# A change to a kernel

A Trainium2 kernel in Tile. Each change is traced through the code before it is run; then its result is given, and at the end why.

## The inputs

From the reference program:

~~~python
D_MODEL = 1024
BATCH = 1
SEQ = 512
DEPTH = 2
N_MIXERS = 4
RMS_EPS = 1e-6
LN_EPS = 1e-5
NEG_INF = -1e30
BIG = 1e9
D_FF = -(-8 * D_MODEL // (3 * 256)) * 256
CONV_WIDTH = 31
NSA_HEAD_DIM = 64
NSA_HEADS = D_MODEL // NSA_HEAD_DIM
NSA_KV_GROUPS = 4
NSA_CMP_BLOCK = 32
NSA_CMP_STRIDE = 16
NSA_SLC_BLOCK = 64
NSA_TOP_N = 16
NSA_LOCAL_BLOCKS = 2
NSA_WINDOW = 512
NSA_Q_CHUNK = 32
NSA_PROJ = NSA_HEADS * NSA_HEAD_DIM + 6 * NSA_KV_GROUPS * NSA_HEAD_DIM + 3 * NSA_HEADS
ROPE_THETA = 500000.0
ROPE_DIMS = NSA_HEAD_DIM // 4
S5_GROUP = 16
S5_STATE = 64
S5_N_GROUPS = D_MODEL // S5_GROUP
POOL_WINDOWS = (2, 4, 8, 16)
POOL_GROUP = D_MODEL // len(POOL_WINDOWS)
kernel_name = 'hybrid_conv_nsa_s5_pool_trunk'
~~~

## The kernel

This version passes the check below. Parts that the changes do not touch are left out, as marked.

~~~python
import math
from contextlib import ExitStack
import numpy as np
import concourse.bass as bass
import concourse.tile as tile
from concourse import mybir
from concourse._compat import with_exitstack
F32 = mybir.dt.float32
F32R = mybir.dt.float32r
BF16 = mybir.dt.bfloat16
I32 = mybir.dt.int32
AF = mybir.ActivationFunctionType
ALU = mybir.AluOpType
AX = mybir.AxisListType
PSUM = bass.MemoryType.PSUM
P = 128
T = 512
D = 1024
NK = 8
FF = 2816
NF = 22
# ... lines 22 to 28 left out
V_NM0, V_NF0, V_NM1, V_NF1 = 0, 8, 16, 24
# ... lines 30 to 69 left out
    9: {"b": "x2 x3 d2 w r7", 4: "N4 N5 x4 x5"},
    10: {"b": "r8 w k2 d4", 2: "m0 h0", 4: "s6789 a0", 7: "t0"},
    11: {"b": "c0 w", 5: "b0 r9 i0"},
    12: {1: "q0 q1 w m0q r10", 5: "yc"},
    13: {1: "q2 q3 w r11 k4", 5: "p0", 6: "p1"},
}
V_BESIDE = (
    (("w r12", "st0", "p2m", "sABCD a1"), ("w sa", "t1", "r13 c1", ""), ("w", "", "", "")),
    (("ga", "w", "s0", "s1 b1"), ("", "s2 s3 w", "gb s4 l", "s5 st1"), ("s6 l", "s7 l", "sc cu", "")))
EVAC_V = ((1, 3), ())
V_BANK = (2, 3, 0, 1)
STK_P = (0,)
FILL = ("tr0 P1.0  P1.1 P1.2  P1.3 P1.4  n4 P1.5+d3  k3+P2.0 n5  P2.1+d5 P2.2  P2.3 P2.4  k5 P2.5  n6 n7+P3.0  "
# ... lines 83 to 101 stand in the diff
TABLES_AT = {8: 0, 9: 1, 10: 2, 11: 3, 12: 4}
ROW_ORDER = {0: (0, 1, 2, 3, 4), NR - 1: (0, 1, 2, 7, 5, 6, 3, 4)}
OUT_N = 256
EDGE = 24
APART = 16
ASIDE = 32
BEFORE_SW = 24
SKEW = 4
def _two_pi_pieces():
    rest, out = 2.0 * math.pi, []
    for _ in range(4):
        e = math.floor(math.log2(rest))
        q = 2.0 ** (e - 4)
        piece = math.floor(rest / q) * q
        out.append(piece)
        rest -= piece
    out.append(float(np.float32(rest)))
    return out
class Ordered:
    def __init__(self, tc, eng, on):
        self.tc, self.eng, self.on = tc, eng, on
    def __getattr__(self, name):
        f = getattr(self.eng, name)
        def g(*a, **kw):
            z = f(*a, **kw)
            return self.tc.keep_in_program_order(z) if self.on[0] else z
# ... lines 128 to 133 left out
def trunk(ctx: ExitStack, tc: tile.TileContext, A, out):
    order = [False]
    nc = Engines(tc, order)
    cst = ctx.enter_context(tc.tile_pool(name="cst", bufs=1))
    ctx.enter_context(tc.tile_pool(name="edge", bufs=1, side="right")).tile([P, EDGE], F32, name="edge")
    xp = ctx.enter_context(tc.tile_pool(name="xp", bufs=1))
    wp = ctx.enter_context(tc.tile_pool(name="wp", bufs=3))
    tp = ctx.enter_context(tc.tile_pool(name="tp", bufs=2))
    hx = [ExitStack()]
    hps = [hx[0].enter_context(tc.tile_pool(name="hp", bufs=1, reuse_waits="tile"))]
    cnt = [0]
    def nm(s):
        cnt[0] += 1
        return f"{s}_{cnt[0]}"
    units = []
    def add(name, i, cols):
        units.append((A[name][i], cols))
# ... lines 151 to 158 left out
    def add_ffn(l):
        for i in range(4):
            add("fw_s", l * 4 + i, 1024)
        n = 2 * (NREG - 2) + NST
# ... lines 163 to 169 left out
    for i in range(4):
        add("nw_s", i, 1024)
    for i in range(4):
        add("nw_k", i, 1024)
    for z in QV_ORDER:
        if z < 8:
            add("nw_q", z, 1024)
        else:
            w = VW[z - 8]
            add(f"nw_v{z - 8}a", 0, 3 * w)
            add(f"nw_v{z - 8}a", 1, 3 * w)
            add(f"nw_v{z - 8}b", 0, 2 * w)
    for i in range(8):
        add("nw_o", i, 1024)
    add_ffn(1)
    raws, split, los = {}, {}, set()
    pin = {}
    def after(a, b):
        if b is not None:
            tc.add_manual_dep(a.ins, b.ins.name, mybir.DependencyInfo(
                mybir.DependencyClass.NoSync, mybir.DependencyReason.DATA), reason="order")
        return a
    state = {"next": 0, "end": 18}
    hold = [False]
    def held(ins):
        return tc.keep_in_program_order(ins) if hold[0] else ins
    def parted(ins):
        return ins if hold[0] == "pe" else held(ins)
    def w_dma(i):
        if i in raws or i >= len(units):
            return
        ap, cols = units[i]
        t = wp.tile([P, 1024], F32, tag="wr", name=f"wr{i}")
        nc.sync.dma_start(t[:, :cols], ap)
        raws[i] = t
    def w_hi(i):
        if i in split or i >= len(units):
            return
        w_dma(i)
        cols = units[i][1]
        hi = wp.tile([P, 1024], F32R, tag="wh", name=f"wh{i}", bufs=2)
        lo = wp.tile([P, 1024], F32R, tag="wl", name=f"wl{i}", bufs=2)
        parted(after(nc.scalar.activation(hi[:, :cols], raws[i][:, :cols], AF.Copy), pin.get(AF)))
        split[i] = (hi, lo)
    def w_lo(i=None):
        i = state["next"] if i is None else i
        if i in los or i not in split:
            return
        cols = units[i][1]
        hi, lo = split[i]
        parted(after(nc.vector.tensor_tensor(lo[:, :cols], raws[i][:, :cols], hi[:, :cols], ALU.subtract), pin.get(ALU)))
        los.add(i)
    def next_w(ahead=True):
        i = state["next"]
        w_hi(i)
        w_lo(i)
        state["next"] += 1
        if ahead and i + 1 < state["end"]:
            w_hi(i + 1)
        for k in range(i, min(i + 4, state["end"])):
            w_dma(k)
        return split[i]
    zb = cst.tile([P, P], BF16, name="zb")
    nc.vector.memset(zb, 0.0)
    dummy = cst.tile([P, 8], F32, name="dummy")
    nc.scalar.activation(dummy[:, :1], zb[:, :1], AF.Copy)
    vec = cst.tile([P, NVEC], F32, name="vec")
    nc.sync.dma_start(vec, A["vec"])
    x = [xp.tile([P, T], F32, tag=f"x{m}", name=f"x{m}") for m in range(NK)]
    for m in range(NK):
# ... lines 240 to 245 left out
    wdw = cb.tile([P, NK * TAPS + EDGE + ASIDE], F32, name="wdw")[:, :NK * TAPS]
# ... lines 247 to 253 left out
    def v(col, n=1):
        return vec[:, col:col + n]
# ... lines 256 to 261 left out
    def mm3(ps, wh, wl, xh, xl, first, last):
        held(nc.tensor.matmul(ps, wh, xh, start=first, stop=False))
        held(nc.tensor.matmul(ps, wh, xl, start=False, stop=False))
        held(nc.tensor.matmul(ps, wl, xh, start=False, stop=last))
# ... lines 266 to 281 left out
    def warm(ps, n, behind=None):
        for _ in range(n):
            after(nc.tensor.matmul(ps.rearrange("p (a b) -> p a b", a=4), zb,
                                   zb[:, None, :].to_broadcast([P, 4, P]), start=True, stop=True), behind)
    hh, hl = [None] * NK, [None] * NK
    def split_x(m, gcol):
        hh[m] = hps[0].tile([P, T], F32R, tag=f"hh{m}", name=nm(f"hh{m}"))
        hl[m] = hps[0].tile([P, T], F32R, tag=f"hl{m}", name=nm(f"hl{m}"))
        g = v(gcol + m)
        held(nc.scalar.activation(hh[m], x[m], AF.Copy, scale=g))
        held(nc.vector.scalar_tensor_tensor(hl[m], x[m], g, hh[m], ALU.mult, ALU.subtract))
    def sum_x(m, acc, eng=None, on_v=False):
        sq = acc if m == 0 else tp.tile([P, T], F32, tag="sq", name=nm("sq"))
        if on_v:
            nc.vector.tensor_tensor(sq, x[m], x[m], ALU.mult)
        else:
            nc.scalar.activation(sq, x[m], AF.Square)
        if m > 0:
            (eng or nc.gpsimd).tensor_tensor(acc, acc, sq, ALU.add)
    def finish_x(m, gcol, acc, eng=None):
        split_x(m, gcol)
        sum_x(m, acc, eng)
    def fin(m):
        return nc.vector if m == NK - 1 else nc.gpsimd
    def new_acc():
        return tp.tile([P, T], F32, tag="acc", name=nm("acc"), bufs=1)
    msq = [None]
    def norm_a(acc, pool, tag):
        ps = pool.tile([P, T], F32, tag=tag, name=nm("ssq"))
        for t in range(4):
            held(nc.tensor.matmul(ps[:, t:t + 1], acc[:, t * P:(t + 1) * P], ones1, start=True, stop=True))
        a = cst.tile([P, 4], F32, tag="ra", name=nm("ra"))
        nc.vector.tensor_scalar(a, ps[:, :4], RMS_EPS, None, ALU.add)
        msq[0] = a
        return rsqrt(cst, a, P, 4, "rs4")
    def norm_b(r, pool, tag):
# ... lines 318 to 321 left out
        R = tp.tile([P, T], F32, tag="Rb", name=nm("Rb"), bufs=1)
        nc.scalar.activation(R, ps2, AF.Copy)
        return R
    def proj_start(pool, tag, xh, xl, hooks=None, pre=None):
        hooks = hooks or {}
        pss = [pool.tile([P, T], F32, tag=tag, name=nm("pp")) for _ in range(4)]
        if pre:
            pre(0)
        for i in range(4):
            wh, wl = next_w()
            for k2 in range(2):
                k = 2 * i + k2
                if pre and k + 1 < NK:
                    pre(k + 1)
                if k == 0 and pre:
                    for w, z in ((wh, xh), (wl, xh), (wh, xl)):
                        for m in range(4):
                            held(nc.tensor.matmul(pss[m], w[:, m * P:(m + 1) * P], z[0], start=w is wh and z is xh,
                                                  stop=False))
                for m in range(4 if k or not pre else 0):
                    c = slice(k2 * T + m * P, k2 * T + (m + 1) * P)
                    mm3(pss[m], wh[:, c], wl[:, c], xh[k], xl[k], k == 0, k == NK - 1)
                    if (k, m) in hooks:
                        hooks[k, m]()
                if k2 == 0:
                    w_lo()
                if k in hooks:
                    hooks[k]()
        return pss
    def proj_tile(pool, tag, xh=None, xl=None, mid=None):
        xh, xl = xh or hh, xl or hl
        ps = pool.tile([P, T], F32, tag=tag, name=nm("pp"))
        wh, wl = next_w()
        for k in range(NK):
            c = slice(k * P, (k + 1) * P)
            mm3(ps, wh[:, c], wl[:, c], xh[k], xl[k], k == 0, k == NK - 1)
            if k == 3:
                w_lo()
                if mid:
                    mid()
        return ps
    def conv_module():
        acc = new_acc()
        with ExitStack() as cx:
            cp = cx.enter_context(tc.tile_pool(name="cp", bufs=1, side="right"))
            ct = cx.enter_context(tc.tile_pool(name="ct", bufs=2, side="right"))
            pa = cx.enter_context(tc.tile_pool(name="pa", bufs=1, space=PSUM))
            px = ExitStack()
            pm = px.enter_context(tc.tile_pool(name="pm", bufs=4, space=PSUM))
            pc = px.enter_context(tc.tile_pool(name="pc", bufs=2, space=PSUM))
            warm(pc.tile([P, T], F32, tag="pc", name="warm"), WARM0)
            u = [cp.tile([P, 32 + T], F32, tag=f"u{i}", name=f"u{i}") for i in range(NK)]
            for i in range(NK):
                nc.gpsimd.memset(u[i][:, :32], 0.0)
            vch = [t[:, 32:] for t in u]
            vt = [None] * NK
            band = {}
            def load_band(j):
                t = cp.tile([P, 320, 16], F32, tag="bd", bufs=BAND_BUFS, name=f"bd{j}")
                for h in range(2):
                    tc.keep_in_program_order(nc.gpsimd.dma_start(t[:, 160 * h:160 * h + 160], A["bands"][j, :, 160 * h:160 * h + 160]))
# ... lines 383 to 390 left out
            pend = [pm.tile([P, T], F32, tag="pm", name=nm("pp")) for _ in range(2)]
            hold[0] = True
            for k in range(NK):
# ... lines 394 to 397 left out
                if k % 2 == 0:
                    wh, wl = next_w(False)
# ... lines 400 to 408 left out
                sq = acc if k == 0 else tp.tile([P, T], F32, tag="sq", name=nm("sq"))
# ... lines 410 to 422 left out
            def norm_1():
                nrm["r"] = norm_a(acc, pa, "pa")
            def norm_2():
                nrm["R"] = norm_b(nrm["r"], pa, "pa")
            pe = tc.keep_in_program_order
            def glu_1(i, pA, pG):
                R = nrm["R"]
# ... lines 430 to 472 left out
                ps = pm.tile([P, n, 64], F32, tag="pm", name=f"cpe{i}")
# ... lines 474 to 483 left out
            def conv_nb(i):
                j = PE_CONV.index(i)
                nb = cp.tile([P, 8, 64], F32, tag="c", bufs=2, name=f"nb{i}")
                pe(nc.gpsimd.tensor_tensor(
                    nb, ph[:, PH_B + 8 * j:PH_B + 8 * j + 8].unsqueeze(2).to_broadcast([P, 8, 64]),
                    sh["sp"][:, None, :].to_broadcast([P, 8, 64]), ALU.subtract))
                sh["g", i] = ups[i][:, :, 4:], nb, SPLIT.get(i, 8)
                sh["v", i] = views()
            def conv_ev(i, ps, g0, n):
                ce, nb, _ = sh["g", i]
                gs = slice(g0, g0 + n)
                pe(nc.vector.tensor_tensor(ce[:, gs], ps, nb[:, gs], ALU.add))
                nc.sync.dma_start(sh["v", i][1][:, gs], ce[:, gs])
                pe(nc.scalar.activation(nb[:, gs], ce[:, gs], AF.Square))
# ... lines 498 to 507 left out
            def ln_shift(i):
                ps = pa.tile([P, T], F32, tag="pa", name="shift")
                pe(nc.tensor.matmul(ps, onesb, vt[i], start=True, stop=True))
                s = ct.tile([P, T], F32, tag="s", name="s", bufs=1)
                pe(nc.scalar.activation(s, ps, AF.Copy, scale=float(D / 128)))
                s2 = cp.tile([P, 8, 64], F32, tag="c", bufs=2, name="s2")[:16]
                pe(nc.scalar.activation(s2, by_phase(ps[:16]), AF.Copy, scale=float(D / 128)))
# ... lines 515 to 519 left out
            def ln_stat(i):
                pe(nc.vector.tensor_tensor(vch[i], vt[i], sh["s"], ALU.subtract))
# ... lines 522 to 524 left out
            def ln_sum(n, q):
                if n == 0:
                    sh["ps"] = pa.tile([P, T], F32, tag="pst", name="lnst", bufs=1)
                for e, z in enumerate((vch[LN_ORDER[n]], q)):
                    r0 = 64 * (n % 2) + 32 * e
                    pe(nc.tensor.matmul(sh["ps"][r0:r0 + 32], onesb[:, :32], z, start=n < 2, stop=n >= NLN - 2))
            def ph_sum(j):
                if j == 0:
                    sh["G"] = pm.tile([P, 8, 64], F32, tag="pm", name="lng")
                ce, q, n = sh["g", PE_CONV[j]]
                for g0 in range(0, 8, n):
                    gs = slice(g0, g0 + n)
                    for e, z in enumerate((ce, q)):
                        r0 = 64 * (j % 2) + 32 * e
                        pe(nc.tensor.matmul(sh["G"][r0:r0 + 32, gs], ph[:, :32], z[:, gs], start=j < 2,
                                            stop=j >= len(PE_CONV) - 2 and g0 + n == 8))
            def ln_tok():
                rows = ct.tile([P, 8, 64], F32, tag="ptap", name="rows", bufs=3)
                pe(nc.scalar.activation(rows, by_phase(sh["ps"]), AF.Copy))
                ps = pm.tile([P, 4, 2, 2, 32], F32, tag="pm", name="lnrt")
# ... lines 545 to 549 left out
            def ln_rows():
                red = ct.tile([P, 64], F32, name="red", bufs=1)
                nc.vector.tensor_reduce(red, sh["G"].rearrange("p g t -> p t g"), AX.X, ALU.add)
                ps = pa.tile([P, 8], F32, tag="pst", name="lnpt", bufs=1)
# ... lines 554 to 567 left out
                for z, tag in ((rs, "pa"), (mr, "pst")):
                    pb = pa.tile([P, T], F32, tag=tag, name=nm("lnb"), bufs=1)
# ... lines 570 to 572 left out
                    out_.append(pb)
# ... lines 574 to 576 left out
            pA = proj_tile(pm, "pm")
            norm_1()
            pG = proj_tile(pm, "pm", mid=norm_2)
            glu_2(0, *glu_1(0, *pend))
            for i in range(2, NK):
                n, c = state["next"], TAPS_AT[i]
                w_hi(n + 1)
                z = glu_1(i - 1, pA, pG)
                w_lo(n + 1)
                glu_2(i - 1, *z)
                if i == 6:
                    ps = [conv_mm(2, 0, 8)]
                    make_band(3)
                    ps.append(conv_mm(3, 0, 8))
                    taps(c[0])
                    ln_shift(LN_ORDER[0])
                elif i == 7:
# ... lines 594 to 599 left out
                pA = proj_tile(pm, "pm")
                taps(c[-2])
                w_hi(n + 2)
                w_lo(n + 2)
# ... lines 604 to 606 left out
                elif i == 7:
# ... lines 608 to 610 left out
                pG = proj_tile(pm, "pm")
                taps(c[-1])
            z = glu_1(7, pA, pG)
            glu_2(7, *z)
            state["end"] = len(units)
# ... lines 616 to 624 left out
            q.append(ln_stat(LN_ORDER[1]))
# ... lines 626 to 632 left out
            for g0 in range(0, 8, n):
                ps = conv_mm(7, g0, n)
                if g0 == 0:
                    w_hi(state["next"])
                    w_lo()
# ... lines 638 to 642 left out
            hold[0] = False
            rs, mr = ln_rows()
            px.close()
            po = cx.enter_context(tc.tile_pool(name="po", bufs=6, space=PSUM, reuse_waits="tile"))
            ah, al = [], []
            lny = {}
            def ln_norm(i):
# ... lines 650 to 654 left out
                pe(nc.vector.tensor_tensor(vch[i], vch[i], mr, ALU.subtract))
                lny[i] = ct.tile([P, T], F32, tag="A", bufs=3, name=f"lny{i}")
                if i == 0:
                    box["a"] = [cp.tile([P, NK, T], F32R, tag="bd", bufs=BAND_BUFS, name=f"a{s}") for s in range(2)]
                ah.append(box["a"][0][:, i, :])
                for z in (ah[i], lny[i]):
                    pe(nc.scalar.activation(z, vch[i], AF.Silu, scale=v(V_LNG + i), bias=v(V_LNB + i)))
            def ln_out(i):
                if i == 0:
                    ln_norm(0)
                if i + 1 < NK:
                    ln_norm(i + 1)
                al.append(box["a"][1][:, i, :])
                pe(nc.vector.tensor_tensor(al[i], lny[i], ah[i], ALU.subtract))
            box = {}
            hold[0] = True
            pss = proj_start(po, "po", ah, al, pre=ln_out)
            hold[0] = False
# ... lines 673 to 685 stand in the diff
            pm = cx.enter_context(tc.tile_pool(name="fpm", bufs=6, space=PSUM, reuse_waits="tile"))
            pa = cx.enter_context(tc.tile_pool(name="fpa", bufs=2, space=PSUM, reuse_waits="tile"))
            sx = ExitStack()
            sx.enter_context(tc.tile_pool(name="aside", bufs=1, side="right")).tile([P, ASIDE], F32, name=nm("aside"))
            sb = sx.enter_context(tc.tile_pool(name="sb", bufs=1, side="right", reuse_waits="tile"))
# ... lines 691 to 705 stand in the diff
                al[f] = pool.tile([P, T], F32R, tag=f"al{f}", name=nm("al"))
# ... lines 707 to 751 stand in the diff
            def s_load(n):
                if n < NALL:
                    raw[n] = sw.tile([P, T], F32, tag="r22", bufs=2, name=nm("r22"))
                    nc.sync.dma_start(raw[n], fw_x(n)[:, :T])
            def s_pre(n):
                if n < NALL:
                    S[n] = sw.tile([P, 2 * T], F32, tag="S", bufs=3, name=nm("S"))
                    pe(nc.gpsimd.dma_start(S[n], fw_x(n)[:, :2 * T]))
            def s_acc(n):
                if n < NALL:
                    pe(nc.gpsimd.dma_start(S[n].rearrange("p (a b) -> p a b", a=2),
                                           fw_x(n)[:, None, 2 * T:].to_broadcast([P, 2, T]), accum_op=ALU.add))
            def s_add(n):
                if n < NALL:
                    w = raws[u0 + n + (NR if n >= NST else 0)]
                    t = S2[n] = sw.tile([P, 2 * T], F32, tag="S2", name=nm("S2"))
                    pe(nc.gpsimd.tensor_tensor(t[:, :T], S[n][:, :T], w[:, :T], ALU.add))
                    pe(nc.gpsimd.tensor_tensor(t[:, T:], t[:, :T], w[:, T:2 * T], ALU.add))
            def s_part(n, key, *of):
                h_ = sw.tile([P, len(of) * T], F32R, tag=key + "h", name=nm("sh"))
                l_ = sw.tile([P, len(of) * T], F32R, tag=key + "l", name=nm("sl"))
                for i, z in enumerate(of):
                    c = slice(i * T, (i + 1) * T)
                    pe(nc.scalar.activation(h_[:, c], z, AF.Copy))
                    pe(nc.vector.tensor_tensor(l_[:, c], z, h_[:, c], ALU.subtract))
                part[n, key] = (h_, l_)
            def s_g1(n):
                if n < NALL:
                    s_part(n, "ga", S[n][:, :T], S2[n][:, :T])
            def s_g2(n):
                s_part(n, "gb", S[n][:, T:], S2[n][:, T:])
            def product(ps, w, i, b, first, last):
                wh, wl = w
                for c in range(4):
                    k = slice(i * T + c * P, i * T + (c + 1) * P)
                    t = slice(b * H, (b + 1) * H)
                    for q, (p_, m_) in enumerate(((wh, bh), (wh, bl), (wl, bh))):
                        pe(nc.tensor.matmul(ps[:, :H], p_[:, k], m_[c][:, t], start=first and c == 0 and q == 0,
                                            stop=last and c == 3 and q == 2, skip_group_check=True))
            def copied(ps, tag):
                t = ft.tile([P, H], F32, tag=tag, name=nm(tag))
                pe(nc.scalar.activation(t, ps[:, :H], AF.Copy))
                return t
            def bank():
                return pm.tile([P, T], F32, tag="pm", name=nm("st"))
            def tail(q):
                product(q["a"], part[q["n"], "gc"], 0, 6, False, True)
                def post():
                    y, g = new_y(NREG + q["n"]), q["g"]
                    pe(nc.vector.tensor_tensor(y[:, :H], q["a"][:, :H], g[:, :H], ALU.mult))
                    pe(nc.vector.tensor_tensor(y[:, H:], q["t"], g[:, H:], ALU.mult))
                return post
            def finish(q):
                pe(nc.scalar.activation(q["g"], q["g"], AF.Silu))
                q["t"] = ft.tile([P, H], F32, tag="t22", name=nm("t22"))
                pe(nc.vector.tensor_tensor(q["t"], q["a"][:, :H], q["c5"], ALU.subtract))
            def pair(n, prev):
                q = dict(n=n, a=bank())
                last = n == NST - 1
                w1 = next_w(False)
# ... lines 812 to 815 left out
                s_acc(n + 2)
                s_pre(n + 3)
                if not last:
                    s_add(n + 1)
                s_load(n + 2)
                q["d"] = bank()
                product(q["d"], part[n, "ga"], 0, 3, True, True)
# ... lines 823 to 827 left out
                w_hi(state["next"])
                w_lo()
                product(q["a"], part[n, "ga"], 1, 5, False, True)
                s_part(n, "gc", raw[n])
                b = bank()
                product(b, w1, 1, 1, True, True)
                c2 = copied(q["a"], "c2")
                if not last:
                    s_g1(n + 1)
                else:
                    product(q["a"], part[n, "gb"], 0, 4, False, True)
                product(q["d"], part[n, "gb"], 1, 2, False, True)
                g = q["g"] = ft.tile([P, T], F32, tag="g", name=nm("g"))
                pe(nc.vector.tensor_tensor(g[:, :H], b[:, :H], c1, ALU.subtract))
                if not last:
# ... lines 843 to 873 stand in the diff
            rh, rw, pss = {}, {}, {}
            for f in range(EARLY):
                rh[f] = ah[f], al[f]
            def row_part(f):
                if f in ROW_SLOT:
                    t = sw.tile([P, 2 * T], F32R, tag=ROW_SLOT[f], name=nm("row"))
                    rh[f] = h_, l_ = t[:, :T], t[:, T:]
                else:
                    rh[f] = h_, l_ = [sw.tile([P, T], F32R, tag="gc" + e, name=nm("row")) for e in "hl"]
                pe(nc.scalar.activation(h_, ys[f], AF.Copy))
                pe(nc.vector.tensor_tensor(l_, ys[f], h_, ALU.subtract))
            def block(c, d, e, neg=False):
                h_, l_ = bh[c][:, d], bl[c][:, d]
                if neg:
                    pe(nc.scalar.activation(h_, e, AF.Copy, scale=-1.0))
                    pe(nc.vector.scalar_tensor_tensor(l_, e, -1.0, h_, ALU.mult, ALU.subtract))
                else:
                    pe(nc.scalar.activation(h_, e, AF.Copy))
                    pe(nc.vector.tensor_tensor(l_, e, h_, ALU.subtract))
            def raw_blocks(c):
                y1, y2 = ys[SROWS[c]], ys[SROWS[c + 4]]
                block(c, slice(0, H), y1[:, :H], True)
                block(c, slice(H, 3 * H), y2)
                for z, a, b, o in ((y1[:, :H], y1[:, :H], y1[:, H:], ALU.subtract),
                                   (y1[:, H:], y1[:, H:], y2[:, H:], ALU.subtract),
                                   (y2[:, H:], y1[:, :H], y2[:, H:], ALU.add),
                                   (y2[:, :H], y2[:, :H], y2[:, H:], ALU.subtract)):
                    pe(nc.vector.tensor_tensor(z, a, b, o))
            def sum_blocks(c):
                block(c, slice(3 * H, 5 * H), ys[SROWS[c]])
                block(c, slice(5 * H, 7 * H), ys[SROWS[c + 4]])
            def row_mm(j, ms):
                wh, wl = rw[j]
                for m in ms:
                    if m not in pss:
                        pss[m] = pa.tile([P, T], F32, tag="pa", name=nm("st")) if m in (3, 4) else bank()
                    c = slice(m * P, (m + 1) * P)
                    mm3(pss[m], wh[:, c], wl[:, c], *rh[RROWS[j]], j == 0, j == NR - 1)
            def start(j):
                rw[j] = next_w(False)
                if j:
                    w_hi(state["next"])
                    w_lo()
            hold[0] = True
# ... lines 918 to 921 left out
            w_hi(state["next"])
            post()
            w_lo()
            for m in (7, 5, 6):
                pss[m] = bank()
            row_mm(0, (5, 6, 7))
            for j in range(1, NR):
                start(j)
                for f in ROW_AT.get(j, ()):
# ... lines 931 to 935 left out
                if j == NR - 3:
                    s_add(NST)
                if j == NR - 2:
                    s_g1(NST)
                if j == NR - 1:
                    s_g2(NST)
                if j in TABLES_AT and layer == 0:
                    hold[0], order[0] = False, True
                    between(TABLES_AT[j])
                    hold[0], order[0] = True, False
                row_mm(j, ROW_ORDER.get(j, range(NK)))
            for m in ROW_ORDER[NR - 1]:
                pe(nc.vector.tensor_tensor(x[m], x[m], pss[m], ALU.add))
            acc = new_acc() if gnext is not None else None
            def add_half(m, h, ps):
                z = x[m][:, h * H:(h + 1) * H]
                pe(nc.vector.tensor_tensor(z, z, ps[:, :H], ALU.add))
            def take_half(m, h, t):
                z = x[m][:, h * H:(h + 1) * H]
                pe(nc.vector.tensor_tensor(z, z, t, ALU.subtract))
            def store(m, h=None):
                if gnext is None:
                    c = slice(0, T) if h is None else slice(h * H, (h + 1) * H)
                    nc.sync.dma_start(out[m][:, c], x[m][:, c])
            def give(m):
                if gnext is not None:
                    hold[0], order[0] = False, True
                    finish_x(m, gnext, acc, nc.gpsimd)
                    hold[0], order[0] = True, False
            def out_tail(q):
                product(q["a"], part[q["n"], "gc"], 0, 5, False, True)
            def out_pair(n, prev):
# ... lines 968 to 971 left out
                w1 = next_w(False)
# ... lines 973 to 975 left out
                s_acc(n + 2)
                s_pre(n + 3)
                s_add(n + 1)
                s_load(n + 2)
                q["d"] = bank()
                product(q["d"], part[n, "ga"], 0, 3, True, True)
                take_half(m0, 0, copied(q["a"], "c1"))
                w_hi(state["next"])
                w_lo()
# ... lines 985 to 993 left out
                product(q["a"], part[n, "ga"], 1, 6, False, True)
# ... lines 995 to 998 left out
                s_g1(n + 1)
                take_half(m0, 1, c2)
                if end:
                    product(q["a"], part[n, "gb"], 0, 4, False, True)
                    add_half(m1, 1, q["a"])
                    store(m1, 1)
                product(q["d"], part[n, "gb"], 1, 2, False, True)
# ... lines 1006 to 1008 left out
                else:
                    product(q["a"], part[n, "gb"], 0, 4, False, True)
# ... lines 1011 to 1023 left out
            hold[0] = False
            sx.close()
        return acc
    def rope_tables():
# ... lines 1028 to 1049 left out
        def sines():
# ... lines 1051 to 1053 left out
            nc.scalar.activation(cosT, n, AF.Sin, bias=halfpi, scale=-1.0)
# ... lines 1055 to 1058 left out
    def nsa(acc, cosT, sinT, gnext):
        cx = ExitStack()
        def pool(cxx, name, bufs, **kw):
            return cxx.enter_context(tc.tile_pool(name=name, bufs=bufs, **kw))
# ... lines 1063 to 1110 left out
        def qk_bc(C, y2, scale=1.0):
# ... lines 1112 to 1146 left out
        box = {}
        def norm_1():
            box["r"] = norm_a(acc, p2, "p2")
        def norm_2():
            box["R"] = norm_b(box["r"], p2, "p2")
        def nsa_hooks():
# ... lines 1153 to 1160 left out
            for i, z in enumerate(NSA_HOOKS):
                fs = [f[q] for q in z]
                hs[i] = lambda fs=fs: [g() for g in fs]
            return hs
        order[0] = True
        pss = proj_start(px, "px", hh, hl, nsa_hooks())
        order[0] = False
        rt, R = box["r"], box["R"]
# ... lines 1169 to 1299 left out
        def pe(ins):
            return ins if order[0] else tc.keep_in_program_order(ins)
        def q_pair(p):
# ... lines 1303 to 1313 left out
            def stacks(jj):
                j = 2 * p + jj
                S2 = qk.tile([P, 1088], F32R, tag="S", name=nm("St"), bufs=3)
                for par in range(2):
                    ls = slice(64 - par * 64, 128 - par * 64)
                    q2 = box["q2", jj][par]
                    S = S2[:, par * T:par * T + T]
# ... lines 1321 to 1367 left out
        def run(z):
            for f in z.split():
                extra[f]()
        def sums(name, cs, n):
            if ("sq", name) not in box:
                box["sq", name] = p2.tile([P, T], F32, tag="O", name=nm("psq"), bufs=1)
# ... lines 1374 to 1403 left out
        for i, (g, n, scale) in enumerate((("k", 12, 1.0), (0, 8, -SCALE), (1, 8, -SCALE))):
# ... lines 1405 to 1423 left out
        def evacuate(e, ps, hi=True):
# ... lines 1425 to 1428 left out
        for e in range(2, 14):
# ... lines 1430 to 1437 left out
            wh, wl = next_w(False)
# ... lines 1439 to 1454 left out
        def v_mm(wn, pst, k0, n, w, hooks):
            wh, wl = wn
# ... lines 1457 to 1479 left out
        def v_half(hf, pst, *hooks):
            w = VW[hf]
            for i, (k0, n) in enumerate(((0, 3), (3, 3), (6, 2))):
# ... lines 1483 to 1485 left out
                v_mm(wn, pst, k0, n, w, hooks[i])
# ... lines 1487 to 1516 left out
            U["P"] = q3[(2 * j + br - 1) % 2].tile([P, 1280], F32, tag="Pm", name=nm("Pm"), bufs=2)
# ... lines 1518 to 1522 left out
        def score(U, t):
# ... lines 1524 to 1528 left out
            tq = slice(t * P, (t + 1) * P)
# ... lines 1530 to 1536 left out
            nc.scalar.activation(Pt, Pt, AF.Exp, bias=mx, scale=-1.0, accum_out=sm)
            if t % 2 == 0:
                late.append((U, t))
# ... lines 1540 to 1553 left out
        def flip(parts, tag, eng):
# ... lines 1555 to 1562 left out
                    pe(nc.tensor.transpose(pt[:, c:c + P], u["P"][:, o:o + P], ident))
# ... lines 1564 to 1566 left out
            else:
                eng.activation(t_, pt, AF.Copy)
        ob, outs = {}, []
        def values(Us):
# ... lines 1571 to 1580 left out
            for kc in (2, 3, 1, 0):
                last = br == 2 and kc == 0
                for par in range(2):
                    g = slice((2 * a + par) * DH, (2 * a + par + 1) * DH)
                    pe(nc.tensor.matmul(o[par * 64:par * 64 + 64, P * kc:], vf[br][:, kc, g], Us[par][kc], start=False,
                                        stop=last))
                if last:
                    outs.append((j, o))
        def out_parts():
            if outs:
                j, o = outs.pop()
                h_ = op.tile([P, T], F32R, tag=f"o{j}", name=nm("oh"))
                l_ = oha.tile([P, T], F32R, name=nm("ol"))
                nc.scalar.activation(h_, o, AF.Copy)
                behind(lambda: nc.vector.tensor_tensor(l_, o, h_, ALU.subtract))
                oh.append(h_)
                ol.append(l_)
# ... lines 1598 to 1610 left out
        extra["wd"] = lambda: [w_dma(state["next"] + i) for i in range(3)]
        for i in range(2):
            extra[f"w{i}"] = lambda i=i: (w_hi(state["next"] + i), behind(lambda: w_lo(state["next"] + i)))
# ... lines 1614 to 1616 left out
        def run_fill():
            catch_up()
            if fill_:
                run(fill_.pop(0).replace("+", " "))
# ... lines 1621 to 1624 left out
        for i, (par, t) in enumerate((par, t) for par in range(2) for t in (3, 2, 1, 0)):
# ... lines 1626 to 1631 left out
        pS.append(pool(ax, "apS2", 1, space=PSUM, **rw))
# ... lines 1633 to 1636 left out
        q3.append(pool(ax, "q3", 2, **rw))
        box["q4"] = pool(ax, "q4", 2, **rw)
        for n in range(1, N + 2):
            S = n < N
# ... lines 1641 to 1668 left out
            if F:
                flip(((ua, 0),), "t0", nc.scalar)
                flip(((ub, 0),), "t0", nc.scalar)
            out_parts()
        catch_up()
        order[0] = False
        ax.close()
        p2x.close()
        hx[0] = ExitStack()
        hps[0] = pool(hx[0], "hp2", 1, reuse_waits="tile")
        with ExitStack() as cxo:
            po = pool(cxo, "apo", 8, space=PSUM, **rw)
            acc = new_acc()
# ... lines 1682 to 1689 stand in the diff
        cx.close()
        return acc
    acc = conv_module()
    cx0.close()
    rope = []
    def tables(i):
        if not rope:
            rope.extend(rope_tables())
        rope[2][i]()
    acc = ffn(acc, V_NM1, 0, tables)
    cosT, sinT = rope[:2]
    acc = nsa(acc, cosT, sinT, V_NF1)
    ffn(acc, None, 1)
# ... lines 1703 to 1736 left out
def _layout(a):
    f = {k: np.asarray(a[k]) for k in a}
    o = {}
    o["xT"] = f["x"][0].T.reshape(NK, P, T)
# ... lines 1741 to 1744 left out
    for base, v in ((V_NM0, f["norm_mix"][0]), (V_NF0, f["norm_ffn"][0]), (V_NM1, f["norm_mix"][1]),
# ... lines 1746 to 1764 left out
    bdw = f["conv_b_dw"][0].reshape(NK, 16, 8)
    for n, i in enumerate(PE_CONV):
        o["ph"][:, PH_B + 8 * n:PH_B + 8 * n + 8] = np.tile(bdw[i], (8, 1))
    wdw = f["conv_w_dw"][0]
    o["wdw"] = wdw.reshape(TAPS, NK, P).transpose(2, 1, 0).reshape(P, NK * TAPS)
    wt = np.zeros((len(PE_CONV), 8, 16, 8, 5, 8, 16), np.float32)
    c16 = np.arange(16)
    for n, i in enumerate(PE_CONV):
# ... lines 1773 to 1784 left out
    def tiles(w):
        n = w.shape[1] // P
        return w.reshape(NK, P, n, P).transpose(2, 1, 0, 3).reshape(n, P, 1024)
# ... lines 1788 to 1796 left out
    fs, fi, fx, rows, prs = [], [], [], [], []
    for l in range(2):
        w = pairs(f["ffn_w_in"][l], FF)
        fs.append(start_units(w[:, :T]))
        t = tiles(w[:, T:])
        r = 2 * (NREG - 2)
        gate, up = t[r::2], t[r + 1::2]
        fi.append(np.concatenate([t[:r], gate]))
        w = f["ffn_w_out"][l].reshape(NF, P, D)
        rows.append(w[list(RROWS)])
        t = w[list(SROWS)].reshape(8, P, NK, P).transpose(2, 1, 0, 3).reshape(NK, P, 1024)
        prs.append(t[0::2])
        gate, up = np.concatenate([gate, t[0::2]]), np.concatenate([up, t[1::2]])
        fx.append(np.concatenate([up[:, :, T:], gate[:, :, :T], up[:, :, :T]], 2))
    o["fw_s"], o["fw_in"], o["fw_x"] = np.concatenate(fs), np.concatenate(fi), np.concatenate(fx)
# ... lines 1812 to 1817 left out
    for hf in range(2):
        z = kv[1 + hf][1] if hf else np.concatenate([kv[1][1], gt], 1)
        z = z.reshape(NK, P, VW[hf]).transpose(1, 0, 2)
# ... lines 1821 to 1831 left out
def kernel(**inputs):
# ... lines 1833 to 1838 left out
    out = nc.dram_tensor("outT", (NK, P, T), F32, kind="ExternalOutput").ap()
# ... lines 1840 to 1844 left out
~~~

## The check

Each version is built for the chip and then run in the instruction-level simulator with its race detector on. The run must end, and the outputs must be finite and agree with the reference within bounds. A version can fail by a data race, a semaphore race, a deadlock, NaN or inf, wrong values, a read of memory that it has not written, or a refusal by the build. The simulator fills memory that was never written with NaN and refuses most reads of bytes that still belong to an earlier tile. Tile gives a tile its slot at its first write; tiles of one tag take their slots in the order in which the code first writes them, while other ready work may be reordered; a deadlock over slots is found when the kernel is built.

## Change 1, to the kernel above

~~~diff
--- before.py
+++ after.py
@@ -83,19 +83,17 @@
         "P3.1 P3.2  P3.3 P3.4  wd P3.5  w0 -  w1").split()
 SQB = 4
 Q2B = 4
-FFN_H = ((1, 1), (3, 0))
-NREG = 5
+NREG = 4
 NST = NF - NREG
 NB = 7
 EARLY = 3
-OPERAND_AT = {0: 0, 2: 1, 3: 2, 4: 3}
 SROWS = tuple(range(3, 11))
-RROWS = tuple(f for f in range(NF) if f not in SROWS)
+RROWS = (0, 1, 2, 11, 20, 12, 13, 14, 15, 16, 17, 18, 19, 21)
 NR = len(RROWS)
 NOUT = NK // 2
 NALL = NST + NOUT
-ROW_SLOT = {11: "gah", 12: "gal", 13: "S2", 14: "gbh", 15: "gbl", 16: "gah", 17: "gal", 18: "S2", 19: "gbh", 20: "gbl"}
-ROW_AT = {1: (21, 11), 2: (12,), 3: (13,), 4: (14,), 5: (15,), 6: (16,), 7: (17,), 8: (18,), 9: (19,), 10: (20,)}
+ROW_SLOT = {f: ("gah", "gal", "S2", "gbh", "gbl")[i % 5] for i, f in enumerate(RROWS[3:13])}
+ROW_AT = {1: (21, 11), **{j: (RROWS[j + 2],) for j in range(2, 11)}}
 RAW_AT = {2: 0, 4: 1, 6: 2, 8: 3}
 SUM_AT = {3: 0, 5: 1, 7: 2, 9: 3}
 FINISHED = 2
@@ -673,13 +671,19 @@
             acc = new_acc()
             for m in range(NK):
                 ps = pss[m] if m < 4 else proj_tile(po, "po", ah, al)
+                order[0] = m == NK - 1
                 nc.vector.tensor_tensor(x[m], x[m], ps, ALU.add)
-                finish_x(m, V_NF0, acc, fin(m))
+                if m < NK - 1:
+                    finish_x(m, V_NF0, acc, fin(m))
+                else:
+                    sum_x(m, acc, fin(m))
+                order[0] = False
         return acc
     def ffn(acc, gnext, layer, between=None):
         gcol = (V_NF0, V_NF1)[layer]
         H = T // 2
-        pe = tc.keep_in_program_order
+        def pe(ins):
+            return ins if order[0] else tc.keep_in_program_order(ins)
         with ExitStack() as cx:
             fp = cx.enter_context(tc.tile_pool(name="fp", bufs=1, side="right", reuse_waits="tile"))
             ft = cx.enter_context(tc.tile_pool(name="ft", bufs=1, side="right", reuse_waits="tile"))
@@ -691,15 +695,20 @@
             sx.enter_context(tc.tile_pool(name="apart", bufs=1, side="right")).tile([P, BEFORE_SW], F32, name=nm("apart"))
             sw = sx.enter_context(tc.tile_pool(name="sw", bufs=1, side="right", reuse_waits="tile"))
             box = {}
+            ops = []
             def norm_1():
-                with tc.high_priority(offset=200):
-                    box["r"] = norm_a(acc, pa, "pa")
+                box["r"] = norm_a(acc, pa, "pa")
             def norm_2():
                 box["R"] = norm_b(box["r"], pa, "pa")
-            hold[0] = "pe"
-            pss = proj_start(pm, "pm", hh, hl, {FFN_H[0]: norm_1, FFN_H[1]: norm_2})
-            hold[0] = False
-            R = box["R"]
+                nc.scalar.activation(dummy[:, 2:3], zb[:, :1], AF.Silu)
+            def split_last(part):
+                m, g = NK - 1, v(gcol + NK - 1)
+                if part == 0:
+                    hh[m] = hps[0].tile([P, T], F32R, tag=f"hh{m}", name=nm(f"hh{m}"))
+                    hl[m] = hps[0].tile([P, T], F32R, tag=f"hl{m}", name=nm(f"hl{m}"))
+                    nc.scalar.activation(hh[m], x[m], AF.Copy, scale=g)
+                else:
+                    nc.vector.scalar_tensor_tensor(hl[m], x[m], g, hh[m], ALU.mult, ALU.subtract)
             ah, al, ys = {}, {}, {}
             def divide(f, pool):
                 ah[f] = pool.tile([P, T], F32R, tag=f"ah{f}", name=nm("ah"))
@@ -707,45 +716,54 @@
                 held(nc.scalar.activation(ah[f], ys[f], AF.Copy))
                 held(nc.vector.tensor_tensor(al[f], ys[f], ah[f], ALU.subtract))
             def new_y(f):
-                k = f - NREG
-                if f < EARLY or f == NREG - 1 or k >= 2 * NK:
+                k = f - EARLY - 1
+                if f < EARLY or k >= 2 * NK:
                     ys[f] = tp.tile([P, T], F32, tag="sq", name=nm("y"))
-                elif k < 0 and f < NREG - 1:
+                elif k < 0:
                     ys[f] = fp.tile([P, T], F32, tag=f"y{f}", name=nm("y"))
                 else:
                     ys[f] = hps[0].tile([P, T], F32, tag=f"h{'hl'[k // NK]}{k % NK}", name=nm("y"))
                 return ys[f]
-            def act(f, pG, pU):
-                g = ft.tile([P, T], F32, tag="g", name=nm("g"))
-                nc.vector.tensor_tensor(g, pG, R, ALU.mult)
+            gs = {}
+            def act_g(f, pG):
+                g = gs[f] = ft.tile([P, T], F32, tag="g", name=nm("g"))
+                nc.vector.tensor_tensor(g, pG, box["R"], ALU.mult)
                 nc.scalar.activation(g, g, AF.Silu)
+            def act_y(f, pU):
                 y = new_y(f)
-                nc.vector.tensor_tensor(y, pU, R, ALU.mult)
-                nc.vector.tensor_tensor(y, y, g, ALU.mult)
-                if f < EARLY:
-                    with tc.high_priority(offset=-60):
-                        divide(f, fp)
+                nc.vector.tensor_tensor(y, pU, box["R"], ALU.mult)
+                nc.vector.tensor_tensor(y, y, gs[f], ALU.mult)
             bh, bl = [], []
             ball = sb.tile([P, 8 * NB * H + 2 * SKEW], F32R, name=nm("ball"))
-            def operand(c):
+            def operand_z(c):
                 z, zt = (sw.tile([P, 2 * T], F32, tag="gagb"[c % 2 * 2:][:2] + e, name=nm("z")) for e in "hl")
                 for i in range(2):
-                    nc.vector.scalar_tensor_tensor(z[:, i * T:(i + 1) * T], x[c + 4 * i], v(gcol + c + 4 * i), R,
+                    nc.vector.scalar_tensor_tensor(z[:, i * T:(i + 1) * T], x[c + 4 * i], v(gcol + c + 4 * i), box["R"],
                                                    ALU.mult, ALU.mult)
-                b11, b12, b21, b22 = (z[:, i * H:(i + 1) * H] for i in range(4))
+                h_, l_ = (ball[:, SKEW + (2 * c + i) * NB * H:SKEW + (2 * c + i + 1) * NB * H] for i in range(2))
+                bh.append(h_)
+                bl.append(l_)
+                ops.append((z, zt))
+            def operand_t(c):
+                z, zt = ops[c]
+                b22, b21 = z[:, 3 * H:], z[:, 2 * H:3 * H]
                 nc.vector.tensor_tensor(zt[:, :T].rearrange("p (a b) -> p a b", a=2),
                                         z[:, :T].rearrange("p (a b) -> p a b", a=2),
                                         z.rearrange("p (a b) -> p a b", a=2)[:, :, H:], ALU.subtract)
                 nc.vector.tensor_tensor(zt[:, T:T + H], zt[:, :H], b22, ALU.add)
                 nc.vector.tensor_tensor(zt[:, T + H:], b21, zt[:, T:T + H], ALU.subtract)
-                h_, l_ = (ball[:, SKEW + (2 * c + i) * NB * H:SKEW + (2 * c + i + 1) * NB * H] for i in range(2))
-                nc.scalar.activation(h_[:, :H], b11, AF.Copy, scale=-1.0)
-                nc.vector.scalar_tensor_tensor(l_[:, :H], b11, -1.0, h_[:, :H], ALU.mult, ALU.subtract)
-                for d, e in ((slice(H, 3 * H), z[:, T:]), (slice(3 * H, NB * H), zt)):
-                    nc.scalar.activation(h_[:, d], e, AF.Copy)
-                    nc.vector.tensor_tensor(l_[:, d], e, h_[:, d], ALU.subtract)
-                bh.append(h_)
-                bl.append(l_)
+            def operand_h(c):
+                z, zt = ops[c]
+                nc.scalar.activation(bh[c][:, :H], z[:, :H], AF.Copy, scale=-1.0)
+                nc.scalar.activation(bh[c][:, H:3 * H], z[:, T:], AF.Copy)
+            def operand_l(c):
+                z, zt = ops[c]
+                nc.vector.scalar_tensor_tensor(bl[c][:, :H], z[:, :H], -1.0, bh[c][:, :H], ALU.mult, ALU.subtract)
+                nc.vector.tensor_tensor(bl[c][:, H:3 * H], z[:, T:], bh[c][:, H:3 * H], ALU.subtract)
+            def operand_th(c):
+                nc.scalar.activation(bh[c][:, 3 * H:], ops[c][1], AF.Copy)
+            def operand_tl(c):
+                nc.vector.tensor_tensor(bl[c][:, 3 * H:], ops[c][1], bh[c][:, 3 * H:], ALU.subtract)
             S, S2, raw, part = {}, {}, {}, {}
             def fw_x(n):
                 return A["fw_x"][layer * NALL + n]
@@ -843,31 +861,50 @@
                     product(q["a"], part[n, "gb"], 0, 4, False, True)
                 pe(nc.vector.tensor_tensor(g[:, H:], q["d"][:, :H], c2, ALU.subtract))
                 return q
-            act(0, pss[0], pss[1])
-            act(1, pss[2], pss[3])
-            u0 = state["next"] + 2 * (NREG - 2)
-            for n in range(3):
-                s_pre(n)
-                s_load(n) if n < 2 else None
-            for f in range(2, NREG):
-                mids = []
-                for z in range(2):
-                    mids.append(proj_tile(pm, "pm"))
-                    i = 2 * (f - 2) + z
-                    if i in OPERAND_AT:
-                        with tc.high_priority(offset=-120):
-                            operand(OPERAND_AT[i])
-                    if i < 2:
-                        s_acc(i)
-                    if i == 2 * (NREG - 2) - 2:
-                        s_add(0)
-                act(f, *mids)
+            u0 = state["next"] + 4 + 2 * (NREG - 2)
+            def s_first():
+                for n in range(3):
+                    s_pre(n)
+                    s_load(n) if n < 2 else None
+            def in_turn(*fs):
+                def run():
+                    for f, *z in fs:
+                        f(*z)
+                return run
+            def reg_tile(hooks):
+                wh, wl = next_w()
+                ps = pm.tile([P, T], F32, tag="pm", name=nm("pp"))
+                for k in range(NK):
+                    c = slice(k * P, (k + 1) * P)
+                    mm3(ps, wh[:, c], wl[:, c], hh[k], hl[k], k == 0, k == NK - 1)
+                    if k in hooks:
+                        in_turn(*hooks[k])()
+                return ps
+            order[0] = True
+            pss = proj_start(pm, "pm", hh, hl, {
+                (0, 0): in_turn((split_last, 0)),
+                (0, 2): in_turn((w_lo,)),
+                (0, 3): norm_1,
+                (1, 0): in_turn((split_last, 1)),
+                (1, 3): in_turn((norm_2,), (operand_z, 0), (operand_t, 0)),
+                2: in_turn((operand_h, 0), (operand_l, 0), (operand_th, 0), (s_first,)),
+                3: in_turn((operand_tl, 0), (operand_z, 1)),
+                4: in_turn((operand_t, 1), (operand_h, 1), (operand_l, 1), (operand_th, 1)),
+                5: in_turn((operand_tl, 1), (operand_z, 2)),
+                6: in_turn((operand_t, 2), (operand_h, 2), (operand_l, 2), (operand_th, 2)),
+                7: in_turn((operand_tl, 2)),
+            })
+            pG = reg_tile({0: ((s_acc, 0), (act_g, 0, pss[0])), 3: ((w_lo,), (operand_z, 3), (operand_h, 3)),
+                           5: ((act_y, 0, pss[1]), (operand_t, 3))})
+            pU = reg_tile({0: ((s_acc, 1), (operand_l, 3), (operand_th, 3)), 4: ((w_lo,), (operand_tl, 3))})
+            pG3 = reg_tile({0: ((act_g, 1, pss[2]), (divide, 0, fp), (act_y, 1, pss[3]), (act_g, 2, pG)),
+                            4: ((s_add, 0), (w_lo,), (act_y, 2, pU))})
+            pU3 = reg_tile({0: ((s_g1, 0),), 4: ((w_lo,), (divide, 1, fp), (divide, 2, fp), (act_g, 3, pG3))})
+            act_y(3, pU3)
+            order[0] = False
             hx[0].close()
             hx[0] = ExitStack()
             hps[0] = hx[0].enter_context(tc.tile_pool(name="hp", bufs=1, reuse_waits="tile"))
-            w_hi(state["next"])
-            w_lo()
-            s_g1(0)
             q = None
             for n in range(NST):
                 q = pair(n, q)
@@ -1682,8 +1719,13 @@
             for m in range(NK):
                 ps = proj_tile(po, "po", oh, ol)
                 pin.clear()
+                order[0] = m == NK - 1
                 nc.vector.tensor_tensor(x[m], x[m], ps, ALU.add)
-                finish_x(m, gnext, acc, fin(m))
+                if m < NK - 1:
+                    finish_x(m, gnext, acc, fin(m))
+                else:
+                    sum_x(m, acc, fin(m))
+                order[0] = False
         ox.close()
         sx.close()
         qx.close()
~~~

### Trace

1. The hunks in diff order.
- Constants: NREG goes from 5 to 4, so NST is 18 and NALL 22. FFN_H and OPERAND_AT go. RROWS, ROW_SLOT and ROW_AT are rewritten (tags gah, gal, S2, gbh, gbl).
- Conv tail: for m = 7 only `sum_x` runs, under `order[0]`, so hh7/hl7 are not written there. `pe` becomes a function of `order[0]`.
- Norm and split: `split_last` writes hh7/hl7; `norm_2` adds a Silu into `dummy[:, 2:3]`.
- `new_y` remaps the tags sq, y3, hh*, hl*. `act` and `operand` are cut into pieces.
- The projection start becomes hooks plus four `reg_tile` calls (tags pm, wr, wh, wl, g, S, S2).
- NSA tail: the same m = 7 change.

2. Weight units. `add_ffn` has `n = 2 * (NREG - 2) + NST` = 4 + 18 = 22. In `_layout`, `r = 2 * (NREG - 2)` = 4. Columns past T give 40 tiles: 4 in `t[:r]` and 18 gates, 22 again. fw_x holds 18 + 4 = 22 = NALL. The use at lines 163-169 and the DRAM shapes are left out. Order: fw_s holds g0 u0 g1 u1, then g2 u2 g3 u3; the code uses pss[0..3], pG, pU, pG3, pU3 in that sequence.

3. Does `u0` still point at the first gate unit? With b = `state["next"]` before `proj_start`, `u0 = b + 4 + 4` = b+8. `s_add(0)` sits in pG3 at k = 4. pG3 takes unit b+6 and `range(i, i + 4)` loads b+6..b+9, so `raws[b+8]` exists. For n >= 18 the index adds NR = 14: at j = 11 the current unit is u0+29 and loads reach u0+32 = u0+18+14.

4. Is hh7 read before it is written? `proj_start` gets the list `hh` itself and reads `xh[k]` at k = 7. `split_last(0)` at (0,0) replaces `hh[7]` and `hl[7]`; the ACT write is there and the DVE write of hl7 at (1,0). All PE reads of index 7 come later, as do the `reg_tile` reads. x[7] is final by the ordered add, and `hps[0]` is the pool the other seven used. The gain is `v(gcol + 7)`, the same column as before.

5. Does every weight have its low part? `next_w()` performs `w_hi(i)`, `w_lo(i)`, then `w_hi(i+1)`. At (0,2) `w_lo` does b+1; the later call at k2 == 0 returns because b+1 is in `los`. pG does b+5 at k = 3; pU, pG3 and pU3 do b+6, b+7, b+8 at k = 4. The removed `w_hi(state["next"])`, `w_lo()` are covered by pU3. wr has 3 slots: pU3 loads b+10 into the slot of b+7, whose `w_lo` was in pG3; pair 0 loads b+11 into that of b+8, read by `s_add(0)`, `w_hi` and `w_lo`, all emitted earlier.

6. Could the strict order lock over PSUM? pm has 6 slots: pss 0-3, pG, pU. pG3 needs one: `act_g(0, pss[0])` at pG k = 0 frees pss[0]. pU3 takes pss[1]'s, freed by `act_y` at pG k = 5. Pair 0 asks for more: pss[2], pss[3] and pG are read at pG3 k = 0. Each release is emitted before the write that needs it. The two pa slots serve norm_a and norm_b; part of norm_b is left out.

7. Same question for operands. c = 0 and 2 use gah/gal; c = 1 and 3 use gbh/gbl.
- c = 0: z, t at (1,3); h, l, th at k = 2; tl at k = 3. `operand_z(2)` comes at k = 5, after all six.
- c = 1: z at 3, t/h/l/th at 4, tl at 5. `operand_z(3)` comes at pG k = 3.
- c = 2 ends with tl at k = 7, before `s_g1(0)` retakes gah/gal in pU3.
- c = 3: `operand_h` at pG 3 reads only z; t at 5; l and th at pU 0; tl at pU 4.

Is zt read unwritten anywhere? th and tl always follow t. The pieces cover H, H..3H and 3H..7H, the ranges of the old loop, and b21/b22 are the same slices.

8. Tag g has one slot. g0: act_g at pG 0, `act_y(0)` at pG 5. g1 follows at pG3 k = 0, then `act_y(1)`, then g2; `act_y(2)` at k = 4; g3 at pU3 4. No write precedes its release.

9. Tag sq has 2 slots. y0 (pG 5), y1 (pG3 0), y2 (pG3 4). y2 takes y0's slot, and `divide(0)` was emitted before `act_y(1)`. y1 and y2 are divided in pU3. Then f = 20 and 21 have k = 16 and 17, hence sq again, taking the slots of y1 and y2. f = 3 goes to y3, f = 4..19 to hh0..hl7, sixteen tags. Would two held rows block later squares? Row 21 is split at j = 1 and row 20 at j = 2, both before `give` makes a new sq.

10. Rows. RROWS is 0,1,2,11,20,12..19,21: 14 entries, all of 0..21 outside 3..10, and the host packs `w[list(RROWS)]`. ROW_AT[j] = RROWS[j+2], so index i is split at j = i-2 and used at j = i. Its slot's earlier holder, index i-5, was used at j = i-5. Index 8 (f = 15) takes gah at j = 6, after index 3 at j = 3. Last: index 12 (f = 19) at j = 10 takes gbl from index 7, used at 7. `s_add(NST)` at 11 takes S2 from index 10 (used at 10). `s_g1` at 12 takes gah/gal from indices 8 and 9. `s_g2` at 13 takes gbh/gbl from 11 and 12, used by j = 12.

11. Can PE wait on something behind it? At (0,3) the norm_a matmuls wait for acc, whose last add is on DVE under `order[0]`, emitted before `proj_start`. At (1,3) norm_b waits for the DVE reciprocal root from (0,3). `w_hi(b+2)` at k = 2 follows the R copy on ACT and needs the unit-b matmuls, emitted up to (1,3). Every wait points backwards in emission order.

12. Neighbours and races. `pe` under `order[0]` returns the instruction already kept by `Ordered`. The S loads and their accumulating DMA touch the same tile S; the Trainium skill warns that an accumulate needs the earlier DMA's semaphore. Both DMAs name S[n] as destination, so the tile's access history gives that wait. The Silu into `dummy` reads zb, set at the start. GpSimd meets no PSUM: `fin(7)` is DVE and works on SBUF. Removed names FFN_H, OPERAND_AT, `act`, `operand` and `R` do not recur in the printed ffn lines.

13. Space: ball, S, S2, y3 and the ah/al tags keep their sizes; no tag is added.

14. Weighing: no fault was followed to a failure. The riskiest new access is the late hh7/hl7 written inside the matmul group that reads it; the hooks (0,0) and (1,0), both before k = 7, close it. Remaining doubt lies in the strict order over slots and the lines left out. The forecast is a pass.

Verdict before the run: it passes the check (chance of passing: 82 in 100).

### Result

The version passed the check.

## Why change 1 passed

A near version deadlocked:

~~~text
DeadlockException: Deadlock detected!
Tile r22_490_5317 (needed by I-5318, InstDMACopy from kernel.py::773) is waiting for a slot of tag 'r22' of pool 'sw' (bufs=2); all of that tag's slots are held by r22_432_4495, r22_449_4624.
Tile wr66_5177 (needed by I-5178, InstDMACopy from kernel.py::201) is waiting for a slot of tag 'wr' of pool 'wp' (bufs=3); all of that tag's slots are held by wr63_5047, wr64_5095, wr65_5138.
Tile posf_5108 (needed by I-5110, InstTensorCopy from kernel.py::124) is waiting for a slot of tag 'sq' of pool 'tp' (bufs=2); all of that tag's slots are held by pos_5069, y_453_4655.
[cut]
~~~

From that version to this one:

~~~diff
--- before.py
+++ after.py
@@ -89,10 +89,10 @@
 EARLY = 3
 SROWS = tuple(range(3, 11))
-RROWS = tuple(f for f in range(NF) if f not in SROWS)
+RROWS = (0, 1, 2, 11, 20, 12, 13, 14, 15, 16, 17, 18, 19, 21)
 NR = len(RROWS)
 NOUT = NK // 2
 NALL = NST + NOUT
-ROW_SLOT = {11: "gah", 12: "gal", 13: "S2", 14: "gbh", 15: "gbl", 16: "gah", 17: "gal", 18: "S2", 19: "gbh", 20: "gbl"}
-ROW_AT = {1: (21, 11), 2: (12,), 3: (13,), 4: (14,), 5: (15,), 6: (16,), 7: (17,), 8: (18,), 9: (19,), 10: (20,)}
+ROW_SLOT = {f: ("gah", "gal", "S2", "gbh", "gbl")[i % 5] for i, f in enumerate(RROWS[3:13])}
+ROW_AT = {1: (21, 11), **{j: (RROWS[j + 2],) for j in range(2, 11)}}
 RAW_AT = {2: 0, 4: 1, 6: 2, 8: 3}
 SUM_AT = {3: 0, 5: 1, 7: 2, 9: 3}
@@ -182,5 +182,5 @@
     add_ffn(1)
     raws, split, los = {}, {}, set()
-    pin, last = {}, {}
+    pin = {}
     def after(a, b):
         if b is not None:
~~~

The riskiest place is tag `sq` of pool `tp`, two slots. `new_y` now takes `k = f - EARLY - 1` (f - 4), so `k >= 2 * NK` holds for f = 20 and 21: both rows sit in `sq`. At j = 8 `between(TABLES_AT[j])` first builds the rope tables, with `order[0]` true, and these also take `sq` tiles (their lines are left out; the message shows `pos` and `posf`).

The near version splits row 20 only at `10: (20,)`. Its message has `posf_5108` waiting for `sq`, held by `pos_5069` and `y_453_4655`; the latter is likely row 20, since row 21 is split at j = 1. `posf` stands in program order ahead of j = 10, so the split that frees the row never comes. The `wr` and `r22` waits are likely consequences.

Here `RROWS` puts 20 at index 4, so `ROW_AT[2]` is `(20,)`: both rows are split by j = 2 and the slots come free before j = 8. The passing kernel kept `10: (20,)` safely because `k = f - NREG` with 5 gave k = 15, tag `hl7`; of these two rows only 21 used `sq`.

Rule, from the code and message: a held tile's release must not stand behind the ordered write that needs its slot. The failure arises at build, so no program reaches a chip.

The trace in hindsight. The forecast was right. Step 9 decided it: f = 20 and 21 take `sq`, "Row 21 is split at j = 1 and row 20 at j = 2". It measured this only against `give`, though; the earlier claimant is the rope tables from j = 8, so the margin is narrower than it suggests. Step 10's recount of the row slots holds (index 12, f = 19, at j = 10 in gbl). Step 2's unit order rests on the left-out `start_units`, and step 6 leaves part of norm_b unseen. The pass settles, for the build and simulator, the doubt about strict order over slots.

To carry over. When a change moves one more long-lived tile into a shared small-`bufs` tag, list every writer of that tag up to its last read, those inside callbacks such as `between` included, and check that the release is emitted before the first program-ordered write needing the slot.
